# A change to a kernel

A Trainium2 kernel in raw Bass. Each change is traced through the code before it is run; then its result is given, and at the end why.

## The inputs

From the reference program:

~~~python
D_MODEL = 2048
BATCH = 1
SEQ = 256
DEPTH = 1
HEAD_DIM = 64
MIX_WIDTH = D_MODEL
SWA_WIDTH = 3 * MIX_WIDTH // 8
SWA_HEADS = SWA_WIDTH // HEAD_DIM
SWA_KV_HEADS = SWA_HEADS // 3
SWA_GROUP = SWA_HEADS // SWA_KV_HEADS
WINDOW = 128
SWA_BLOCK = 128
REL_BUCKETS = 32
REL_MAX_DIST = 128
GLA_WIDTH = 3 * MIX_WIDTH // 8
GLA_HEADS = 4
GLA_DV = GLA_WIDTH // GLA_HEADS
GLA_DK = GLA_DV // 2
GLA_LOWRANK = 16
GLA_CHUNK = 64
GATE_NORMALIZER = 16.0
GATE_LOG_MIN = -1.0
SB_WIDTH = MIX_WIDTH - SWA_WIDTH - GLA_WIDTH
SB_HEADS = SB_WIDTH // HEAD_DIM
SB_BLOCK = 128
D_FF = 4 * D_MODEL
RMS_EPS = 1e-6
NEG_INF = -1e30
PROJ_SIZES = (
    SWA_WIDTH, SWA_KV_HEADS * HEAD_DIM, SWA_KV_HEADS * HEAD_DIM,
    GLA_HEADS * GLA_DK, GLA_HEADS * GLA_DK, GLA_WIDTH, GLA_WIDTH, GLA_LOWRANK,
    SB_WIDTH, SB_WIDTH, SB_WIDTH,
)
PROJ_WIDTH = sum(PROJ_SIZES)
CTX_LEN = 256
GRID_W = 64
N_MIXERS = 3
MIXER_NA = 0
MIXER_GMLP = 1
MIXER_CONV = 2
NA_HEADS = 16
WIN_H = 8
WIN_W = 16
def setup_inputs(seed=0):
    out = dict(first_inputs(seed))
    for name, value in second_inputs(seed + 1).items():
        if name != "x":
            out[name + "_2"] = value
    return out
def setup_inputs(seed=0):
    import zlib
    import numpy as np
    out = dict(_drawn_inputs(seed))
    spreads = {}
    factors = {'swa_sinks': 4.052,
     'gla_gate_b': 4.154,
     'gla_norm': 3.685,
     'sb_out_norm': 2.789,
     'norm_mix_g_2': 8.0,
     'b_ada_2': 3.089,
     'na_q_g_2': 8.0,
     'na_k_g_2': 8.0,
     'na_rpb_2': 8.0,
     'ffn_conv_b_2': 27.274,
     'norm_ffn_g_2': 5.202}
    for name, (base, spread) in spreads.items():
        noise = np.random.default_rng([zlib.crc32(name.encode()), seed]).standard_normal(out[name].shape)
        drawn = base * np.exp(spread * noise) if base else spread * noise
        out[name] = __import__('jax').numpy.asarray(drawn.astype(out[name].dtype))
    for name, factor in factors.items():
        out[name] = (out[name] * factor).astype(out[name].dtype)
    return out
~~~

## The kernel

This version passes the check below. Parts that the changes do not touch are left out, as marked.

~~~python
import math
from contextlib import ExitStack, contextmanager
import numpy as np
import concourse.bass as bass
from concourse import mybir
F32 = mybir.dt.float32
F32R = mybir.dt.float32r
ACT = mybir.ActivationFunctionType
ALU = mybir.AluOpType
AXX = mybir.AxisListType.X
P = 128
S = 256
RT = S // P
D = 2048
KC = D // P
HD = 64
SWA_W = 768
DK, DV, LR, CH = 96, 192, 16, 64
SB_W = 512
NH, NHD = 16, 128
GRID, WIN_W = 64, 16
FFN = 5504
FC = FFN // P
EPS = 1e-6
NEG = -1e30
ADA_W = 768
TAIL_W = 384
ADA_N = 8
CTX_G = 3
PANELS_IN = [
    ("Q0", 0, 384), ("Q1", 384, 384), ("KV", 768, 512), ("CQ", 3600, 512), ("CK", 4112, 512), ("CV", 4624, 512),
    ("GQ", 1280, 384), ("BV0", 2048, 400), ("GK", 1664, 384), ("BV1", 2432, 384), ("BR0", 2816, 384),
    ("BR1", 3200, 384),
]
ORDER_OUT, EARLY = [0, 1, 2, 6, 7, 3, 4, 5], 6
RING = 4
U_IN = 0
BIAS_U = 24
U_OUT = U_IN + 8 * len(PANELS_IN)
U_MLP = U_OUT + 8 * 4
U_NA = U_MLP + 8 * 32
U_WO = U_NA + 12 * 8
U_FFN = U_WO + 8 * 4
U_LAST = U_FFN + 2 * 96
U_DOWN = U_LAST + 4 * 8 + 2 * 8
CONST = {}
_at = 0
for _name, _w in (("ident", 128), ("ones", 128), ("namask", 64), ("tri", 128), ("strict", 128), ("negstrict", 128),
                  ("swamask", 256), ("glamask", 128), ("reset", 256), ("bucket", 256)):
    CONST[_name] = (_at, _at + _w)
    _at += _w
NCONST = _at
def shape_constants():
    c = np.zeros((P, NCONST), np.float32)
    p, f = np.arange(P)[:, None], np.arange(P)[None, :]
    def put(name, v):
        a, b = CONST[name]
        c[:v.shape[0], a:b] = v
    put("ident", (p == f).astype(np.float32))
    put("ones", np.ones((P, P), np.float32))
    put("tri", (p >= f).astype(np.float32))
    put("strict", (p < f).astype(np.float32))
    put("negstrict", np.where(p < f, 0.0, NEG).astype(np.float32))
    put("swamask", np.concatenate([np.where(f > p, 0.0, NEG), np.where(f <= p, 0.0, NEG)], 1).astype(np.float32))
    qc, kc = np.arange(P)[:, None] % GRID, np.arange(GRID)[None, :]
    first = np.clip(qc - WIN_W // 2, 0, GRID - WIN_W)
    put("namask", np.where((kc >= first) & (kc < first + WIN_W), 0.0, NEG).astype(np.float32))
    put("glamask", ((p // CH == f // CH) & (p <= f)).astype(np.float32))
    put("reset", np.broadcast_to((np.arange(S) % CH != 0).astype(np.float32), (P, S)))
    dist = (-np.arange(S)) % P
    ratio = np.log(np.maximum(dist, 1).astype(np.float32) / np.float32(16)) / np.float32(math.log(128 / 16))
    large = np.minimum(16 + (ratio * np.float32(16)).astype(np.int32), 31)
    bucket = np.where(dist < 16, dist, large)
    put("bucket", (np.arange(32)[:, None] == bucket[None, :]).astype(np.float32))
    return c
COLS0 = [("norm_mix", 0, 16), ("norm_mlp", 16, 16), ("norm_mix_g_2", 32, 16), ("norm_ffn_g_2", 48, 16),
         ("c_2", 64, 16), ("c_ctx_2", 80, 16)]
R_MIXG, R_QG, R_KG = 96, 112, 113
C_ADAB, C_GATEB, C_CONV = 114, 210, 214
NCOLS = C_CONV + 4 * 2 * FC
NROWS_DMA = 2 + 8 + 8
AHEAD = 2
NA_SCALE = float(NHD) ** -0.5
# ... lines 84 to 90 stand in the diff
    def mark(self, ins):
        ins.then_inc(self.sem, 1)
        self.n += 1
    def wait(self, back=0):
        value = self.n - back
        for var, per in self.turns:
            value = var * per + value
        self.eng.wait_ge(self.sem, value)
    def done(self, ins):
        self.mark(ins)
        self.wait()
    @contextmanager
    def loop(self, start, end, per):
        enter = self.n
        self.n = enter - start * per
        at = self.n
        with self.eng.Fori(start, end) as var:
            self.turns.append((var, per))
            yield var
            self.turns.pop()
        assert self.n - at == per, f"{self.n - at} steps in a turn"
        self.n = enter + (end - start) * per
def program(nc, t, out):
    ctx = ExitStack()
    with ctx:
        def sb(name, shape, dt=F32):
            return ctx.enter_context(nc.sbuf_tensor(name, shape, dt))
        def sem(name):
            return ctx.enter_context(nc.semaphore(name))
        raw = sb("raw", [P, RING, 1024])
        whi = sb("whi", [P, RING, 1024], F32R)
        wlo = sb("wlo", [P, RING, 1024], F32R)
        act2 = sb("act2", [P, 2, KC, 2 * S], F32R)
        ahi, alo = act2[:, 0], act2[:, 1]
        both = act2.rearrange("p h k t -> p h (k t)")
        def own_rows(h, c, t0, n):
            return act2[:, h, c, S + t0:S + t0 + n]
        def ctx_rows(h, c, t0, n):
            at = (512 * c + 512) % (512 * KC)
            return both[:, h, at + t0:at + t0 + n]
        x = sb("x", [P, RT, D])
        cols = sb("cols", [P, NCOLS])
        mods = sb("mods", [P, 96])
        modc = sb("modc", [P, 48])
        cond = sb("cond", [P, 32])
        stat = sb("stat", [P, 168])
        psq, rms2 = sb("psq", [P, RT, 4]), sb("rms2", [P, RT])
        fsq, fsum, frms = sb("fsq", [P, 4, 4]), sb("fsum", [P, 4]), sb("frms", [P, 3, RT])
        acc3 = sb("acc3", [P, TAIL_W])
        tabp = acc3[:, 0:P]
        dec = sb("dec", [P, 16])
        nst = sb("nst", [P, 48])
        coefs = sb("coefs", [P, 48])
        ones_r = sb("ones_r", [P, P], F32R)
        with nc.sbuf_tensor("cst", [P, NCONST], F32) as cst, nc.sbuf_tensor("arena", [P, 17152], F32) as arena:
            pass
        first_dead = CONST["tri"][0]
        sb("kept_consts", [P, first_dead])
        nsq_hi = sb("nsq_hi", [P, 1024], F32R)
        sb("other_areas", [P, NCONST - first_dead - 1024 + 9472])
        nsq_lo = sb("nsq_lo", [P, 1024], F32R)
        sb("last_areas", [P, 17152 - 9472 - 1024])
        ps = ctx.enter_context(nc.psum_tensor("ps", [P, 8, 512], F32))
        G = [ps[:, 0:2, :], ps[:, 2:4, :]]
        Gf = [g.rearrange("p a b -> p (a b)") for g in G]
        X = [ps[:, 4 + b, :] for b in range(4)]
        Z = [ps[:, 4 * q:4 * q + 4, :] for q in range(2)]
        ADA_AT = [ps[:, 3, :], ps[:, 7, :]]
        GD = [ps[:, 4 * q:4 * q + 2, :] for q in range(2)]
        X01 = ps[:, 4:6, :].rearrange("p a b -> p (a b)")
        def C(name):
            return cst[:, CONST[name][0]:CONST[name][1]]
        def area(first, *shape):
            n = int(np.prod(shape))
            v = arena[:, first:first + n]
            if len(shape) == 1:
                return v
            names = "abcd"[:len(shape)]
            return v.rearrange(f"p ({' '.join(names)}) -> p {' '.join(names)}",
                               **{names[i]: shape[i] for i in range(len(shape) - 1)})
# ... lines 171 to 258 left out
        ada_done, ada_mm, ada_col = sem("ada_done"), sem("ada_mm"), sem("ada_col")
# ... lines 260 to 406 left out
        def _(pool):
# ... lines 408 to 470 left out
            with pool.Fori(1, ADA_N - 1) as s:
# ... lines 472 to 494 left out
            for e, steps in ((4, (0, 1)), (5, (2, 3)), (6, (4, 5)), (7, (6, 7))):
                ada_load(ADA_N - 1, e)
# ... lines 497 to 972 left out
        def _(dve):
# ... lines 974 to 1291 left out
            def mlp_half(g, up, cx, last=False):
                s = g * 2 + (0 if up else 1)
                for i in range(2):
                    u0 = g * 64 + (16 * i + (U_MLP if up else U_MLP + 32))
                    for j in range(4, 20):
# ... lines 1297 to 1301 left out
                        slot = 16 * i + j - 4
                        ada_slot(s, [k for k in range(16) if 27 * k // 15 == slot], cx)
# ... lines 1304 to 1321 left out
            def ada_out_wide(s, cx, s_at):
# ... lines 1323 to 1325 left out
                dve.tensor_copy(mods[:, bass.ds(s * 6, 6)], ADA_AT[s_at][:, 0:6]).then_inc(ada_col, 1)
# ... lines 1327 to 1350 left out
            dve.wait_ge(ada_col, 2 * CTX_G)
# ... lines 1352 to 1355 left out
                                         op0=ALU.add, op1=ALU.mult).then_inc(coef_ok, 1)
            dve.wait_ge(ctx_rs, 1)
            dve.tensor_reduce(ssum[:, 10:12], fsq[:, 0:2, 0:2], AXX, ALU.add).then_inc(ctx_rs, 1)
            dve.wait_ge(ctx_rs, 3)
            dve.tensor_scalar(ctxr[:, 1, :], ctxr[:, 1, :], rstd[:, 11:12], None, ALU.mult).then_inc(ctx_ok, 1)
            mlp_half(3, True, False)
            dve.wait_ge(nf_in, 16)
            mlp_half(3, False, False, True)
            cs3 = slice(1536, D)
            for r in range(RT):
                ins = dve.tensor_tensor(xs[:, r, cs3], x[:, r, cs3], nfin[:, cs3], ALU.mult)
                if r == 0:
                    ins.then_inc(y_ok, 1)
                else:
                    own.done(ins)
            own.done(dve.tensor_tensor_reduce(ps[:, 3, :], xs[:, 1, cs3], xs[:, 1, cs3], 1.0, 0.0, ALU.mult, ALU.add, fsq[:, 3, 3:4]))
            dve.wait_ge(fsq_ok, 1)
            own.done(dve.tensor_reduce(fsum[:, :], fsq[:, :, :], AXX, ALU.add))
            own.done(dve.tensor_scalar(frms[:, 0, :], fsum[:, 0:2], EPS / D, EPS * EPS, ALU.mult, ALU.add))
            dve.scalar_tensor_tensor(out=frms[:, 0, :], in0=fsum[:, 2:4], scalar=1.0 / D, in1=frms[:, 0, :],
                                     op0=ALU.mult, op1=ALU.add).then_inc(fvar_ok, 1)
            def scale_piece(c, dst, src, by):
                cs = slice(512 * c, 512 * c + 512)
                dve.tensor_scalar(dst[:, 1, cs], src[:, 1, cs], by, None, ALU.mult).then_inc(xs_v, 1)
            dve.wait_ge(coef_ok, 2)
            dve.wait_ge(frms_ok, 1)
            scale_piece(0, xs, xs, frms[:, 1, 1:2])
            scale_piece(1, xs, xs, frms[:, 1, 1:2])
            split(U_NA, 3)
            turn_step(4, 0)
            scale_piece(2, xs, xs, frms[:, 1, 1:2])
            turn_step(4, 1)
            scale_piece(3, xs, xs, frms[:, 1, 1:2])
            for at in range(2, 8):
                turn_step(4, at)
            def residual_row(r):
                if r == 0:
                    dve.wait_ge(r1_ok, 1)
                own.done(dve.scalar_tensor_tensor(out=x[:, r, :], in0=x[:, r, :], scalar=frms[:, 2, r:r + 1], in1=nfin,
                                                  op0=ALU.mult, op1=ALU.mult))
                if r == 1:
                    dve.sem_inc(x2_ok, 1)
            def spread_early(m):
                if m in (1, 2):
                    residual_row(m - 1)
                if m == 3:
                    dve.wait_ge(ada_col, ADA_N)
                    dve.tensor_tensor(mods[:, 32:48], mods[:, 32:48], cols[:, C_ADAB + 32:C_ADAB + 48], ALU.add)\
                        .then_inc(gate_ok, 1)
            KG, QG = cols[:, R_KG:R_KG + 1], cols[:, R_QG:R_QG + 1]
            def attend_v(i, m, lag=0):
                if m < 4:
                    a = i * 4 + (m - 4)
                    hh, qb = m // 2, m % 2
                    if m == 0:
                        dve.wait_ge(eh_ok, i)
                    dve.wait_ge(n_s, a + 1)
                    dve.wait_ge(n_tr, a + (AHEAD - 1))
                    v = pr[:, m % 2, :]
                    e0 = GRID * (2 - 2 * qb)
                    own.mark(dve.scalar_tensor_tensor(out=v[:, 0:S], in0=X[1][:, 0:S], scalar=NA_SCALE,
                                                      in1=eh[:, hh, e0:e0 + S], op0=ALU.mult, op1=ALU.add))
                    dve.tensor_scalar(v[:, S:2 * S], X[1][:, S:2 * S], NA_SCALE, None, ALU.mult).then_inc(n_t, 1)
                    dve.wait_ge(n_t, a + (1 + AHEAD))
                    own.done(dve.tensor_reduce(nst[:, m:m + 1], v, AXX, ALU.max))
                    dve.tensor_scalar(nst[:, 4 + m:5 + m], nst[:, m:m + 1], -1.0, None, ALU.mult).then_inc(n_nm, 1)
                    dve.wait_ge(n_p, a + 1)
                    own.done(dve.reciprocal(nst[:, 12 + m:13 + m], nst[:, 8 + m:9 + m]))
                    dve.tensor_scalar(v, v, nst[:, 12 + m:13 + m], None, ALU.mult).then_inc(n_pn, 1)
                if m - lag in (3, 5):
                    hh = (m - lag - 3) // 2
                    dve.wait_ge(n_o, i * 4 + (m - lag - 5 + AHEAD))
                    dve.tensor_copy(oT[:, bass.ds(i * 2 + (hh - 2), 1), :], X[3][:, 0:S].unsqueeze(1)).then_inc(n_oc, 1)
            def norm(i, r):
                dve.wait_ge(n_rs, i * 6 + (2 * r + 2 + AHEAD))
                if r < 2:
                    dve.scalar_tensor_tensor(out=kT[:, r, :], in0=Gf[0][:, 512 * r:512 * r + 512], scalar=KG,
                                             in1=nrs[:, 512 * r:512 * r + 512], op0=ALU.mult, op1=ALU.mult)\
                        .then_inc(n_norm, 1)
                else:
# ... lines 1436 to 1443 stand in the diff
                    q = kk // 4
                    if k % 4 == 0:
                        dve.wait_ge(ada_in[q % 2], i * 64 + (16 * 16 + 16 * (q // 2) - 16))
                    ins = ada_term(s, k, ada2[:, q % 2, k % 4, :], (acc3[:, :], acc2)[s], 0, k == 0)
                    if k % 4 == 3:
                        ins.then_inc(ada_done, 1)
                        dve.wait_ge(ada_done, i * 8 + (64 + q - 3))
                    else:
                        own.done(ins)
            def ada_out(i, s):
                dve.wait_ge(ada_mm, i * 2 + (ADA_N + s))
                dve.tensor_copy(mods[:, bass.ds(i * 6 + (45 + 3 * s), 3)], X[1][:, 4 * s:4 * s + 3]).then_inc(ada_col, 1)
            def na_turn(i, first):
                u0 = i * 12 + U_NA
                for m in range(12):
                    if m == 0 and not first:
                        ada_out(i - 1, 1)
                    if not (first and m == 0):
                        split(u0, m + 3)
                    if m in (5, 9):
                        w = 1024 if m == 5 else 512
                        dve.wait_ge(n_sqa, i * 2 + (1 if m == 5 else 2))
                        dve.tensor_tensor(nsq_lo[:, 0:w], nsq[:, 0:w], f(nsq_hi[:, 0:w]), ALU.subtract).then_inc(n_sq, 1)
                    if first:
                        spread_early(m)
                        ada_terms(i, FIRST_TERMS.get(m, ()))
                    else:
                        attend_v(i, m)
                        ada_tail(i, m)
                    if m in (6, 7):
                        norm(i, m - 6)
                    if m == 10:
                        norm(i, 2)
                        if not first:
                            ada_out(i, 0)
            na_turn(0, True)
            with own.loop(1, 8, NA_OWN) as i:
                na_turn(i, False)
            ada_out(7, 1)
            split(U_WO, 3)
            for m in range(7):
                attend_v(8, m, 1)
                if m < 6:
                    split(U_WO, 4 + m)
            dve.wait_ge(a_lo, OT_AT + 14)
            dve.wait_ge(a_hi, OT_AT + 16)
            dve.tensor_tensor(alo[:, 14:16, S:2 * S], oT[:, 14:16, :], f(ahi[:, 14:16, S:2 * S]), ALU.subtract)\
                .then_inc(a_lo, 2)
            def ffn_gate(j):
                if 11 <= j < 19:
                    ada_terms(8, range(2 * j - 22, 2 * j - 20))
                if j == 21:
                    ada_out(8, 0)
                    dve.wait_ge(ada_col, ADA_N + 16)
                    own.done(dve.tensor_tensor(mods[:, 48:96], mods[:, 48:96], cols[:, C_ADAB + 48:C_ADAB + 96], ALU.add))
                    dve.scalar_tensor_tensor(out=coefs[:, 32:48], in0=mods[:, 64:80], scalar=1.0, in1=cols[:, 48:64],
                                             op0=ALU.add, op1=ALU.mult).then_inc(coef_ok, 1)
                if 22 <= j < 26:
                    b = j - 22
                    for c in range(4 * b, 4 * b + 4):
                        own.mark(dve.tensor_scalar(gdiag2[:, P * c:P * c + P], ident, mods[:, 80 + c:81 + c], None, ALU.mult))
                    own.wait()
                    dve.sem_inc(gb_ok, 1)
            def add_gated(n, q, used, done, count, gate, acc=G):
                dve.wait_ge(unit_used, used)
                gg = gate[:, bass.ds(n * 512, 512)].unsqueeze(1).to_broadcast([P, RT, 512])
                v = x[:, :, bass.ds(n * 512, 512)]
                tt = tmp.rearrange("p (r n) -> p r n", r=RT)
                dve.tensor_tensor(tt, acc[q], gg, ALU.mult).then_inc(done, 1)
                dve.wait_ge(done, count)
                own.done(dve.tensor_tensor(v, v, tt, ALU.add))
            def add_last(q, used, done):
                dve.wait_ge(unit_used, used)
                tt = tmp.rearrange("p (r n) -> p r n", r=RT)
                cs = slice(1536, D)
                own.mark(dve.tensor_tensor(tt[:, 0, :], G[q][:, 0, :], gb[:, cs], ALU.mult))
                dve.tensor_tensor(tt[:, 1, :], G[q][:, 1, :], gb[:, cs], ALU.mult).then_inc(done, 1)
                own.wait()
                dve.tensor_tensor(x[:, 0, cs], x[:, 0, cs], tt[:, 0, :], ALU.add).then_inc(x4_ok, 1)
                dve.wait_ge(done, D_WO[q])
# ... lines 1524 to 1625 left out
        def _(pe):
# ... lines 1627 to 1918 left out
            def ctx_step(at):
                if at == 0:
                    pe.wait_ge(ctx_ok, 2)
                if at == 1:
                    pe.wait_ge(ada_col, ADA_N - 1)
# ... lines 1924 to 1931 left out
            def mlp_turn(g, cx, first=False, last=False):
                for i in range(2):
                    for q in range(2):
                        pe.wait_ge(drained[q], g * 4 + (i + D_OUT[q]))
                        if i == 0 and not first:
                            pe.wait_ge(ada_col, g * 2 + (q - 1))
# ... lines 1938 to 1964 left out
            def own_steps(steps):
                for at in steps:
                    if at == 0:
                        pe.wait_ge(ada_col, ADA_N)
# ... lines 1969 to 2003 left out
            def attend_p(i, m, lag=0):
                if m < 4:
# ... lines 2006 to 2010 left out
                    if m == 0:
                        pe.wait_ge(ada_col, i * 2 + (ADA_N - 1))
# ... lines 2013 to 2019 left out
                        pe.wait_ge(n_rs, i * 6 + AHEAD)
                    for k in range(4):
                        ins = pe.transpose(X[2][:, P * k:P * k + P], pr[:, T % 2, P * k:P * k + P], ident)
                    ins.then_inc(n_tr, 1)
                if 2 <= m - lag <= 5:
                    T = m - 2 - lag
                    hh, qb = T // 2, T % 2
                    a = i * 4 + (T - 4)
                    pe.wait_ge(n_pt, a + (1 + AHEAD))
                    if T == 0:
                        pe.wait_ge(drained[1], i + D_MLP[1])
                    if qb == 0:
                        pe.wait_ge(n_oc, i * 2 + (hh - 2 + AHEAD))
                    for k in range(4):
                        ins = pe.matmul(X[3][:, P * qb:P * qb + P], vv[:, k, NHD * hh:NHD * hh + NHD], pT[:, T % 2, P * k:P * k + P],
                                        start=(k == 0), stop=(k == 3))
                    ins.then_inc(n_o, 1)
            def norm_sums(i, r):
                pe.wait_ge(n_sq, i * 2 + (1 if r < 2 else 2))
                pe.wait_ge(n_pt, i * 4 + AHEAD)
                pe.wait_ge(n_rs, i * 6 + (2 * r + AHEAD))
                cs = slice(512 * (r % 2), 512 * (r % 2) + 512)
                pe.matmul(X[2], ones_r[:, :], nsq_hi[:, cs], start=True, stop=False)
                pe.matmul(X[2], ones_r[:, :], nsq_lo[:, cs], start=False, stop=True).then_inc(n_nsum, 1)
            def na_turn(i, first):
                u0 = i * 12 + U_NA
                if first:
                    first_keys()
                for m in range(4 if first else 0, 12):
                    part = m // 4
                    j = m % 4
                    wh, wl = (v[:, m % RING, :].rearrange("p (k n) -> p k n", n=256) for v in (whi, wlo))
                    if m == 0:
                        pe.wait_ge(n_norm, i * 3 + (AHEAD - 1))
                    if m == 4:
                        pe.wait_ge(n_norm, i * 3 + AHEAD)
                    if m == 8:
                        pe.wait_ge(drained[1], i + D_MLP[1])
                    pe.wait_ge(lo_done, u0 + (m + 1))
                    for kk in range(4):
                        k = 4 * j + kk
                        st, sp_ = k == 0, k == KC - 1
                        if part == 0 and sp_:
                            for c in range(2):
                                cs = slice(P * c, P * c + P)
                                for rows_, at in ((own_rows, 0), (ctx_rows, S)):
                                    for y, (a, b) in enumerate(terms(wh[:, kk, cs], wl[:, kk, cs], rows_(0, k, 0, S),
                                                                     rows_(1, k, 0, S), True)):
                                        ins = pe.matmul(G[0][:, c, at:at + S], a, b, start=False, stop=y == 2,
                                                        skip_group_check=True)
                        elif part == 0:
                            for c in range(2):
                                cs = slice(P * c, P * c + P)
                                for y, (a, b) in enumerate(terms(wh[:, kk, cs], wl[:, kk, cs], both[:, 0, 512 * k + S:512 * k + 3 * S],
                                                                 both[:, 1, 512 * k + S:512 * k + 3 * S], True)):
                                    ins = pe.matmul(G[0][:, c, :], a, b, start=st and y == 0, stop=False, skip_group_check=True)
                        elif part == 1:
                            for c in range(2):
                                cs = slice(P * c, P * c + P)
                                for y, (a, b) in enumerate(terms(wh[:, kk, cs], wl[:, kk, cs], own_rows(0, k, 0, S), own_rows(1, k, 0, S), True)):
                                    ins = pe.matmul(X[0][:, S * c:S * c + S], a, b, start=st and y == 0 and c == 0,
                                                    stop=sp_ and y == 2, skip_group_check=True)
                        else:
                            for r in range(4):
                                rows_ = ctx_rows if r >= 2 else own_rows
                                for y, (a, b) in enumerate(terms(wh[:, kk, :], wl[:, kk, :], rows_(0, k, P * (r % 2), P),
                                                                 rows_(1, k, P * (r % 2), P), False)):
                                    ins = pe.matmul(Gf[1][:, S * r:S * r + S], a, b, start=st and y == 0 and r % 2 == 0,
                                                    stop=sp_ and y == 2, skip_group_check=True)
                    ins.then_inc(unit_used, 1)
                    if first and m == 5:
                        pe.wait_ge(gate_ok, 1)
                        pe.wait_ge(a_lo, OT_AT)
                        pe.transpose(X[1][0:KC, 0:P], mods[:, 32:48], ident).then_inc(gate_turned, 1)
                    if not first:
                        attend_p(i, m)
                    if m in (6, 7):
                        norm_sums(i, m - 6)
                    if m == 9 and not first:
                        ada_sums(acc3, X[1], (ada_done, i * 8 + 64))
                    if m == 10:
                        norm_sums(i, 2)
                    if m == 11:
                        ada_sums(acc2, X[1][:, 4:8], (ada_done, i * 8 + (64 + 4)))
            na_turn(0, True)
            with pe.Fori(1, 8) as i:
                na_turn(i, False)
            attend_p(8, 0, 1)
            for n in range(4):
                q = n % 2
                pe.wait_ge(drained[q], n // 2 + D_NA[q])
                for j in range(8):
                    if n == 0:
                        pe.wait_ge(a_lo, OT_AT + 2 * j + 2)
                    unit_rows(U_WO, 8 * n + j, q, 2 * j, S)
                    if n == 0 and j < 6:
                        attend_p(8, j + 1, 1)
                    if 8 * n + j == 17:
                        ada_sums(acc3, X[1], (ada_done, 128))
            for b in range(4):
                pe.wait_ge(drained[b // 2], D_WO[b // 2])
                pe.wait_ge(gb_ok, b + 1)
                pe.matmul(ps[:, b, :], ones, gdiag2[:, 512 * b:512 * b + 512], start=True, stop=True).then_inc(gb_mm, 1)
            def ffn_steps(steps):
                for at in steps:
                    turn_rows(5, xs, [(xs_a, 4 + at // 2 + 1), (xs_v, 4 + at // 2 + 1)], at_=(at,))
            def pair_units(u0, nc_, count, first=False):
                for q in range(2):
                    pe.wait_ge(drained[q], count(q))
                    for j in range(8):
                        if first and q == 0:
                            if j in (0, 1, 2, 3):
                                ffn_steps(((0, 1, 2, 3), (4,), (5,), (6, 7))[j])
                            pe.wait_ge(a_lo, TURN_AT[5] + 2 * j + 2)
                            pe.wait_ge(gb_rd, 4)
                        unit_merged(u0, 8 * q + j, q, nc_, 2 * j)
            def ffn_group(g, first):
                if first:
                    pair_units(U_FFN, 4, lambda q: D_WO[q], True)
                with pe.Fori(1 if first else 0, 4) as n:
                    pair_units(g * 96 + n * 16 + U_FFN, 4, lambda q: g * 6 + n + D_WO[q])
                with pe.Fori(0, 2) as n:
                    for q in range(2):
                        pe.wait_ge(drained[q], g * 6 + n + (D_WO[q] + 4))
                        for j in range(8):
                            if q == 0 and j == 0:
                                pe.wait_ge(f_h, g * 12 + (9 + AHEAD))
                            if q == 0 and j == 6:
                                pe.wait_ge(f_h, g * 12 + (12 + AHEAD))
                            unit_rows(g * 96 + n * 16 + (U_FFN + 64), 8 * q + j, q, 2 * j, S, acc=GD)
            ffn_group(0, True)
            ffn_group(1, False)
            with pe.Fori(0, 2) as n:
                pair_units(n * 16 + U_LAST, 4, lambda q: n + D_F1[q])
            pair_units(U_LAST + 32, 3, lambda q: 2 + D_F1[q])
            for n in range(4):
                pe.wait_ge(drained[n % 2], D_F1[n % 2] + 3 + n // 2)
                for j in range(6):
                    if n == 0 and j == 0:
                        pe.wait_ge(f_h, 30 + AHEAD)
                    if n == 0 and j == 4:
                        pe.wait_ge(f_h, 33 + AHEAD)
                    if n == 3 and j >= 3:
                        if j == 5:
                            last_units(U_DOWN, ((21, 6, 2), (22, 8, 2), (23, 10, 1)), GD[1], S, 10)
                    else:
                        unit_rows(U_DOWN, 6 * n + j, n % 2, 2 * j, S, kc=11, kper=1 if j == 5 else 2, acc=GD)
_INS = ["x", "norm_mix", "w_in", "swa_sinks", "rel_bias", "gla_gate_w", "gla_gate_b", "gla_norm", "swa_out_norm",
        "sb_out_norm", "w_out", "norm_mlp", "w_mlp_in", "w_mlp_out", "norm_final", "c_2", "ctx_2", "c_ctx_2",
        "norm_mix_g_2", "norm_ffn_g_2", "w_ada_2", "b_ada_2", "na_w_qkv_2", "na_q_g_2", "na_k_g_2", "na_rpb_2",
        "na_w_o_2", "ffn_w_up_2", "ffn_conv_w_2", "ffn_conv_b_2", "ffn_w_down_2"]
def kernel(**inputs):
    import concourse.bacc as bacc
    from concourse.bass_utils import run_bass_kernel_spmd
    nc = bacc.Bacc("TRN2", target_bir_lowering=False, num_devices=1)
    arrays, tensors = {}, {}
    for name in _INS + ["consts"]:
        a = shape_constants() if name == "consts" else np.ascontiguousarray(inputs[name])
        arrays[f"in_{name}"] = a
        tensors[name] = nc.dram_tensor(f"in_{name}", a.shape, mybir.dt.from_np(a.dtype), kind="ExternalInput").ap()
    out = nc.dram_tensor("out_x", (1, S, D), F32, kind="ExternalOutput").ap()
    program(nc, tensors, out)
    return run_bass_kernel_spmd(nc, [arrays], core_ids=[0]).results[0]["out_x"]
~~~

## The check

Each version is built for the chip and then run in the instruction-level simulator with its race detector on. The run must end, and the outputs must be finite and agree with the reference within bounds. A version can fail by a data race, a semaphore race, a deadlock, NaN or inf, wrong values, a read of memory that it has not written, or a refusal by the build. The simulator fills memory that was never written with NaN and refuses most reads of bytes that still belong to an earlier tile. The race detector takes semaphore waits and drains, with what follows from them, as order. Queue order serves between TensorE's matmuls and transposes, except in the row-tile case below; on another engine it does not order a compute instruction's write after an earlier compute instruction's read, whatever the distance. It also counts as data races, when nothing orders them, two engines on one PSUM bank and 32-partition quadrant, reads included; two matmuls from different row tiles of one tiling mode into one bank and quadrant; and two Pool instructions in which different Q7 cores both read or both write the same 16 partitions, the cores being counted from each operand's start partition. A wait on an engine's compute instruction covers its earlier compute instructions. Most reads of SBUF or PSUM bytes last written under another tensor's name are refused, padding included.

## Change 1, to the kernel above

~~~diff
--- before.py
+++ after.py
@@ -84,7 +84,7 @@
 NA_OWN = 36
 TURN_AT = [0, KC, 2 * KC, 3 * KC, 4 * KC, 6 * KC]
 OT_AT = 5 * KC
-FIRST_TERMS = {7: range(16, 19), 8: range(19, 23), 9: range(23, 27), 10: range(27, 30), 11: range(30, 32)}
+FIRST_TERMS = {7: range(16, 19), 8: range(19, 23), 9: range(23, 27), 10: range(27, 32)}
 class Steps:
     def __init__(self, eng, sem):
         self.eng, self.sem, self.n, self.turns = eng, sem, 0, []
@@ -1436,8 +1436,8 @@
                     dve.scalar_tensor_tensor(out=qT.rearrange("p a b -> p (a b)"), in0=X[0], scalar=QG,
                                              in1=nrs[:, 0:512], op0=ALU.mult, op1=ALU.mult).then_inc(n_norm, 1)
             def ada_tail(i, slot):
-                ada_terms(i, [3 * slot + c for c in range(3)] if slot < 4 else [8 + slot] if slot < 8 else
-                          [16 + 4 * (slot - 8) + c for c in range(4)])
+                ada_terms(i, [3 * slot + c for c in range(3)] if slot < 4 else [4 + 2 * slot, 5 + 2 * slot] if slot < 8 else
+                          [20 + 4 * (slot - 8) + c for c in range(4)] if slot < 11 else [])
             def ada_terms(i, ks):
                 for kk in ks:
                     s, k = divmod(kk, 16)
~~~

### Trace

1. Hunk 1 alters `FIRST_TERMS`: the terms 30 and 31 move from m=11 to m=10 in the first turn (`acc2`, `ada2`, `ada_done`). Hunk 2 alters `ada_tail`: slots 4–7 take two terms each, slots 8–10 four each from 20, slot 11 none (`acc3`, `acc2`, `ada2`, `ada_in`, `ada_done`).

2. Is every term still issued once, in order? Slots 0–3 give 0..11. Slot 4 gives 12,13; slot 5 gives 14,15; slot 6 gives 16,17; slot 7 gives 18,19; slots 8, 9, 10 give 20..23, 24..27, 28..31. For the first turn, m=7..10 gives 16–18, 19–22, 23–26, 27–31. Nothing is missing or doubled.

3. Does the step count hold? Per turn, 24 of 32 terms call `own.done`; `attend_v` adds three marks for each of four m, which is 12. The sum is 36 = `NA_OWN`. The first turn has 12 such terms both before and after. The loop assertion holds.

4. Do the DVE's own `ada_done` waits hold? For turn i, `i * 8 + (64 + q - 3)` runs from i*8+61 (q=0) to i*8+68 (q=7), each after its own increment. For i=1 that is 69..76; for i=7, 117..124; the tail `ada_terms(8, ...)` starts at 125 and reaches 128. These agree with the PE's 128.

5. Do the input waits arrive in time? The group q=4 is now needed at slot 6 instead of 8, q=5 at 8 instead of 9, q=6 at 9 instead of 10, and q=7 at 10 instead of 11. The buffers `q % 2` are freed earlier too: q=2 ends at slot 3, q=3 at slot 5, q=4 at slot 7, q=5 at slot 8. The loader's lines for these turns are left out, so a cycle through its queue cannot be shown.

6. Is `acc2` overwritten while the PE still reads it? Term 16 now writes it at slot 6. The PE's last read is the m=11 `ada_sums(acc2, ...)` of turn i-1, and `ada_out(i - 1, 1)` at m=0 waits `ada_mm >= (i-1)*2 + 9`. This lies earlier on the DVE, so the read is finished. Whether `acc2` shares an area with something else stands in left-out lines.

7. The sums land in PSUM. The PE writes `X[1]` at m=9 for `acc3` with `(ada_done, i * 8 + 64)`, and `X[1][:, 4:8]` at m=11 for `acc2` with `(ada_done, i * 8 + (64 + 4))`. Both are in bank 5. The DVE reads that bank in `ada_out(i, 0)`: `dve.tensor_copy(..., X[1][:, 4 * s:4 * s + 3])`, at the end of m=10, after `ada_tail` and after `norm(i, 2)`.

8. What kept the m=11 PE write behind that read? Before the change, term 31 ran at DVE slot 11, after the `ada_out(i, 0)` copy, so `ada_done = i*8+68` implied the copy was over. For i=1 now: slot 10 runs 28..31, and term 31 raises `ada_done` to 76. Only afterwards come `norm(1, 2)` and the copy with `ada_wait` value `ada_mm >= 10`. The PE's 76 therefore says nothing about the copy.

9. Does another PE wait order it? At m=11 the PE waits `lo_done >= u0 + 12`; unit 11 is split at DVE m=8. `attend_p` does nothing at 11. At m=10 `norm_sums(i, 2)` waits `n_sq` (DVE m=9), `n_pt` and `n_rs >= i*6+6`; the DVE's `norm(i, 2)` wants `n_rs >= i*6+8`, which follows that PE sum. The PE's `ada_col` wait comes at the next m=0. None reaches the copy. The body of `ada_sums` is left out; the printed calls give it only the `ada_done` wait.

10. Does the reverse order exist? The copy waits `ada_mm >= i*2 + 8`, the m=9 sum, not the m=11 one (i*2+9). So the copy and the PE write are unordered both ways. The columns differ (0:3 against 4:8), but the Trainium skill's PSUM page says two engines in one bank and quadrant collide whatever the columns.

11. In the first turn no `ada_out(i, 0)` runs, so hunk 1 does not create this pair there. The reader of the gate transpose in `X[1]` is left out.

12. Correction to step 8: the wait named there is on the semaphore `ada_mm`; its value stands. From turn 1 on, the DVE read of bank 5 and the PE write to it have lost their only visible order. The forecast is a data race on a PSUM bank; a loader deadlock or a hidden wait in `ada_sums` is the remaining uncertainty.

Verdict before the run: it fails with a data race (chance of passing: 10 in 100).

### Result

The version failed with a data race.

~~~text
PsumBankConflict: PSUM bank conflict (core 0): PE WRITE(ps) and the earlier DVE READ(ps) both use PSUM bank 5, partitions 0-31, and nothing orders them: the earlier instruction is DVE instruction #1132 and engine PE is only synchronized with DVE instructions through #1130.
Prior Instruction I-6561 : DVE TensorCopy out=[dt.float32@mods_set:R[DVE_tmp_6566][[96, 128], [1, 3]]] in=[dt.float32@ps_set+2560:[[4096, 128], [1, 3]]]  update:S[ada_col]++1
Current Instruction I-14592 :  PE Matmult wait:S[ada_done]>=R[PE_tmp_14589] out=[dt.float32@ps_set+2564:[[4096, 128], [1, 1]]] in=[dt.float32@cst_set+128:[[1600, 128], [1, 1]], dt.float32@arena_set+14592:[[17152, 128], [1, 128]]] start_tensor_calc=True stop_tensor_calc=True tile_size=(128, 128) tile_position=(0, 0) 
~~~

## Trying a fix

Step 8 found it. The message's DVE TensorCopy is `ada_out(1, 0)` in bank 5; its PE Matmult is `ada_sums(acc2, ...)` at m=11. `ada_done` covers DVE through #1130, not copy #1132. That sum needs the copy's `ada_col` count, `i * 2 + ADA_N`.

~~~diff
--- before.py
+++ after.py
@@ -2101,4 +2101,6 @@
                         norm_sums(i, 2)
                     if m == 11:
+                        if not first:
+                            pe.wait_ge(ada_col, i * 2 + ADA_N)
                         ada_sums(acc2, X[1][:, 4:8], (ada_done, i * 8 + (64 + 4)))
             na_turn(0, True)
~~~

The copy raises `ada_col` to 10 in turn 1 and 22 in turn 7, matching the new wait. The copy needs only PE work through m=10, so no cycle is visible. The next increment follows this sum through `ada_mm`, so it cannot race with the wait. The earlier refill of `ada2` rests on left-out loader lines, but turn 1 already reached its last term; later turns carry a small risk. Chance of passing: 90 in 100.

The patched version passed the check.

The run confirms that the added `ada_col` wait closes the conflict and brings no deadlock in the simulator; the patched version was not run on a chip. The patch cures the fault and keeps every moved term. It gives up the overlap of the `acc2` sum with the copy, which the old placement did not allow either. Moving `ada_out(i, 0)` before `ada_tail` in slot 10 looks like another cure, but was not run.

## Why change 1 failed

The message itself gives the deciding rule: two engines may not use one PSUM bank and quadrant without order between them, reads included. The Trainium skill's page "PSUM — Partial Sum Buffer" agrees, disjoint columns included. Before the change, term 31 stood in slot 11, behind the copy in program order, so the `ada_done` wait covered both. A chip is harmed when the two accesses overlap, with an error and wrong reads; how often they would overlap was not measured.

The trace in hindsight. Steps 7 to 10 decided it: the copy follows term 31 in slot 10, and no other printed PE wait at m=11 reaches it.

Step 5 is false in one item, "The buffers `q % 2` are freed earlier too: q=2 ends at slot 3": terms 8..11 ended at slot 3 before the change too. Only q=3 (7 to 5), q=4 (8 to 7), q=5 (9 to 8) and the later groups end earlier.

Step 8's "`ada_wait` value" was put right by step 12.

Steps 5, 6, 9 and 11 left doubts on unprinted lines. The failing run settles that `ada_sums` holds no wait reaching the copy. The patched version, with the same term placement, passed, so neither the loader nor an area shared with `acc2` brought a fault in that run, and the first turn raised no conflict over the gate transpose.

To carry over. When work that raises a semaphore is moved earlier on its engine, list the accesses it used to follow: a consumer's wait on that semaphore may also have ordered one of those accesses, here a read of the same PSUM bank at other columns.
